# A change to a kernel

A Trainium2 kernel in raw Bass. Each change is traced through the code before it is run; then its result is given, and at the end why.

## The inputs

From the reference program:

~~~python
D_MODEL = 1024
BATCH = 1
SEQ = 512
DEPTH = 1
ROPE_THETA = 500000.0
EPS = 1e-6
Q_BLOCK = 128
NEG = -1e30
MLA_HEADS = 8
MLA_NOPE = 64
MLA_ROPE = 32
MLA_QK = MLA_NOPE + MLA_ROPE
MLA_V = 64
MLA_Q_LORA = 768
MLA_KV_LORA = 256
NSA_HEADS = 8
NSA_KV_GROUPS = 2
NSA_REP = NSA_HEADS // NSA_KV_GROUPS
NSA_HEAD = 64
NSA_ROT = NSA_HEAD // 4
CMP_LEN = 32
CMP_STRIDE = 16
CMP_HIDDEN = 256
SEL_LEN = 64
SEL_TOP = 8
SEL_Q_BLOCK = 64
WINDOW = 256
N_NSA_BRANCH = 3
FORCE_BONUS = 1e4
KV_W = NSA_KV_GROUPS * NSA_HEAD
N_BRANCH = 2
D_FF = -(-8 * D_MODEL // (3 * 256)) * 256
N_MOD = 6
IN_SIZES = (MLA_Q_LORA, MLA_KV_LORA, MLA_ROPE, NSA_HEADS * NSA_HEAD,
            KV_W, KV_W, KV_W, KV_W, KV_W, KV_W,
            NSA_HEADS * N_NSA_BRANCH, D_MODEL, D_MODEL)
D_IN = sum(IN_SIZES)
DEPTH_2 = 2
HEAD_DIM = 64
N_HEADS = D_MODEL // HEAD_DIM
N_HEADS_A = N_HEADS // 4
N_HEADS_B = N_HEADS // 4
N_HEADS_C = N_HEADS - N_HEADS_A - N_HEADS_B
WIDTH_A = N_HEADS_A * HEAD_DIM
def setup_inputs(seed=0):
    out = dict(first_inputs(seed))
    for name, value in second_inputs(seed + 1).items():
        if name != "x":
            out[name + "_2"] = value
    return out
def setup_inputs(seed=0):
    import zlib
    import numpy as np
    out = dict(_drawn_inputs(seed))
    spreads = {}
    factors = {'norm1_gain': 8.0,
     'mla_q_a_gain': 8.0,
     'mla_kv_a_gain': 8.0,
     'mla_q_gain': 8.0,
     'mla_k_gain': 8.0,
     'nsa_q_gain': 8.0,
     'nsa_kc_gain': 8.0,
     'nsa_ks_gain': 8.0,
     'nsa_kw_gain': 8.0,
     'cmp_pos_k': 8.0,
     'cmp_w1_k': 3.048,
     'cmp_w2_k': 3.172,
     'cmp_pos_v': 4.097,
     'norm2_gain': 7.092,
     'g_mix_2': 2.992,
     'lambda_k1_2': 4.108,
     'lambda_q2_2': 2.84,
     'g_diff_2': 42.848,
     'g_ffn_2': 7.945,
     'conv_b_2': 15.498,
     'g_final_2': 22.924}
    for name, (base, spread) in spreads.items():
        noise = np.random.default_rng([zlib.crc32(name.encode()), seed]).standard_normal(out[name].shape)
        drawn = base * np.exp(spread * noise) if base else spread * noise
        out[name] = __import__('jax').numpy.asarray(drawn.astype(out[name].dtype))
    for name, factor in factors.items():
        out[name] = (out[name] * factor).astype(out[name].dtype)
    return out
~~~

## The kernel

This version passes the check below. Parts that the changes do not touch are left out, as marked.

~~~python
import math
from contextlib import ExitStack
import numpy as np
import concourse.bass as bass
from concourse import mybir
D_MODEL, SEQ = 1024, 512
P = 128
KD = D_MODEL // P
TT = SEQ // P
LAYERS = 2
MLA_HEADS, MLA_NOPE, MLA_ROPE, MLA_V = 8, 64, 32, 64
MLA_QK = MLA_NOPE + MLA_ROPE
Q_LORA, KV_LORA = 768, 256
HEADS, GROUPS, HD = 8, 2, 64
REP = HEADS // GROUPS
ROT = HD // 4
# ... lines 17 to 21 left out
D_FF = 2816
FB = D_FF // P
SLAB, PIECE = 2048, 512
# ... lines 25 to 31 left out
DIFF = 32
N_IN, N_TAIL, N_QB, N_KVB, N_GATE, N_OM, N_ON, N_WOUT = 8, 2, 3, 1, 8, 2, 2, 4
N_UP, N_DOWN, N_IN2 = D_FF // 128, FB // 2, 12
# ... lines 35 to 38 left out
HALVED = N_UP - 4
OPERAND = {"M1": "A11", "M5": "S1", "M4": "A22", "M6": "S2", "M2": "A12", "M3": "S4", "M7": "S3"}
RING = 8
class Products:
    def __init__(self, n_slabs):
        self.order = []
# ... lines 45 to 53 left out
        self.at = {p: j for j, p in enumerate(self.order)}
        total = len(self.order)
        self.slot = [j % RING for j in range(total - 4)] + [4, 5, 6, 7]
        self.before, held = [], {}
        for j, slot in enumerate(self.slot):
            self.before.append(held.get(slot))
            held[slot] = j
        self.after = {before: j for j, before in enumerate(self.before) if before is not None}
        self.free = [max(held[0], held[1]), max(held[2], held[3])]
        self.done, self.pool_low, self.dve_low = [], [], []
        done = pool = vec = 0
        for what, _ in self.order:
            done += what != "M4"
            vec += OPERAND[what] in ("S1", "S4")
            pool += OPERAND[what] in ("A11", "S2", "A12", "S3")
            self.done.append(done)
# ... lines 70 to 92 stand in the diff
        return self.highs + 7 * n + SEVEN.index(what) + 1
    def low(self, n, what):
        if what in ("M5", "V", "M3"):
            order = ("M5", "V", "M3") if n else ("M5", "M3", "V")
            return self.dve_lows + 3 * n + order.index(what) + 1
        return self.pool_lows + 4 * n + {"M1": 1, "M6": 2, "M2": 3, "M7": 4}[what]
    def used(self, n, what):
        return self.done + 6 * n + SEVEN.index(what) + 1
    def gate_slab(self, n):
        return self.up + PLAIN + 2 * n
# ... lines 103 to 108 stand in the diff
                  ("conv_w", LAYERS * 3 * 2 * FB), ("conv_b", LAYERS * 2 * FB)):
# ... lines 110 to 128 left out
def build(nc, xT_d, slabs_d, ada_d, c_d, cols_d, rows_d, consts_d, strips_d, pos_d, cpos_d,
# ... lines 130 to 132 left out
    ds = bass.ds
    ctx = ExitStack()
    with ctx:
        def sb(name, shape, dt=f32):
            return ctx.enter_context(nc.sbuf_tensor(name, shape, dt))
        def sem(name):
            return ctx.enter_context(nc.semaphore(name))
        xT = sb("xT", [P, KD, SEQ])
        raw = sb("raw", [P, 2, SLAB])
        w_hi = sb("w_hi", [P, 2, SLAB], f32r)
        w_lo = sb("w_lo", [P, 2, SLAB], f32r)
        aux = sb("aux", [P, 2, D_MODEL])
# ... lines 145 to 160 left out
        def at(name, offset, shape, dt=f32):
            n = 4 * int(np.prod(shape[1:]))
            assert offset + n <= arena_size, (name, offset + n)
            return nc.alloc_sbuf_tensor_at(name, shape, dt, offset=arena_at + offset)
# ... lines 165 to 229 left out
        f_hi = at("f_hi", 0, [P, KD, SEQ], f32r)
        f_lo = at("f_lo", 16384, [P, KD, SEQ], f32r)
        a_hi = at("a_hi", 32768, [P, FB, SEQ], f32r)
        a_lo = at("a_lo", 77824, [P, FB, SEQ], f32r)
        u_hi = at("u_hi", 86016, [P, KD, SEQ], f32r)
# ... lines 235 to 248 left out
        z2 = at("z2", 32768, [P, 6, TT, 512])
        t4 = at("t4", 81920, [P, KD + 1, SEQ])
        T2 = at("T2", 0, [P, 16, SEQ])
        T2a = at("T2a", 57344, [P, 8, SEQ])
        T2b = aux[:].rearrange("p a (b s) -> p (a b) s", s=SEQ)
# ... lines 254 to 260 stand in the diff
        tok = stats[:, 248:252]
# ... lines 262 to 265 left out
        PS = ctx.enter_context(nc.psum_tensor("PS", [P, 8, 512], f32))
# ... lines 267 to 288 left out
        eps_c = small[:, 0:1]
# ... lines 290 to 298 left out
        slab_loaded = [sem("slab_loaded0"), sem("slab_loaded1")]
        hi_done, slab_split, slab_used = sem("hi_done"), sem("slab_split"), sem("slab_used")
# ... lines 301 to 304 left out
        x_ready, sq_ready, mean_ready, root_ready = sem("x_ready"), sem("sq_ready"), sem("mean_ready"), sem("root_ready")
        pair_ready, squares_folded = sem("pair_ready"), sem("squares_folded")
        part_ready, part_hi, part_low = sem("part_ready"), sem("part_hi"), sem("part_low")
        banks_drained, bank_done, bank_free = sem("banks_drained"), sem("bank_done"), sem("bank_free")
        rotated, lam_summed = sem("rotated"), sem("lam_summed")
# ... lines 310 to 316 stand in the diff
        angles_ready, trig_ready = sem("angles_ready"), sem("trig_ready")
# ... lines 318 to 334 left out
# ... lines 335 to 341 stand in the diff
# ... lines 342 to 346 left out
        w_summed, op_hi, op_pool_low, op_dve_low = sem("w_summed"), sem("op_hi"), sem("op_pool_low"), sem("op_dve_low")
        op_used, snapped = sem("op_used"), sem("snapped")
        c11_taken, c12_taken, c21_taken, c22_taken = (sem("c11_taken"), sem("c12_taken"), sem("c21_taken"),
# ... lines 350 to 355 stand in the diff
        F_HALVED = N_UP - HALVED
# ... lines 357 to 385 left out
        def gate_of(f):
            if f < PLAIN:
                half, b = f // 2 % 2, f % 2
# ... lines 389 to 394 stand in the diff
# ... lines 395 to 472 left out
        def _(pool):
# ... lines 474 to 499 left out
            def layer_low(layer, ct):
# ... lines 501 to 503 left out
                def low(n, what):
                    pool.wait_ge(op_hi, ct.high(n, what))
                    return nc.gpsimd.tensor_tensor(pair_ring(w_lo, ct, n, what), pair_operand(ct, n, what),
                                                   pair_ring(w_hi, ct, n, what).bitcast(f32), ALU.subtract)
# ... lines 508 to 518 left out
                for n in range(PAIRS):
# ... lines 520 to 530 left out
                    if n + 1 < PAIRS:
                        for what in ("M1", "M6", "M2"):
                            low(n + 1, what).then_inc(op_pool_low, 1)
                for a, b in ((0, 512), (512, 1024), (1024, 1536), (1536, 2048)):
                    pool.wait_ge(op_hi, ct.highs + 7 * PAIRS + (1 if b < 2048 else 2))
                    last = nc.gpsimd.tensor_tensor(w_lo[:, g, a:b], raw[:, g, a:b], w_hi[:, g, a:b].bitcast(f32),
                                                   ALU.subtract)
                last.then_inc(slab_split, 1)
# ... lines 539 to 544 stand in the diff
                    if name in ("S1", "S4"):
                        continue
                    if name == "A22":
                        pool.wait_ge(w_summed, 4 * n + 4)
                    pool.wait_ge(op_hi, j + 1)
# ... lines 550 to 555 left out
                def low(j):
                    pool.wait_ge(piece_hi, 4 * n + j + 1)
                    nc.gpsimd.tensor_tensor(w_lo[:, n, cuts[j]], raw[:, n, cuts[j]], w_hi[:, n, cuts[j]].bitcast(f32),
                                            ALU.subtract).then_inc(piece_split, 1)
# ... lines 560 to 634 left out
            for n in [mlp0] + [mlp0 + N_UP + N_DOWN + layer * PER_LAYER + first for layer in range(LAYERS)
                               for first in (0, N_IN2 + N_WOUT)]:
                run(at, n)
                at = n + 2
# ... lines 639 to 644 stand in the diff
                    whole_low(n + 2)
# ... lines 646 to 648 left out
                    pool.wait_ge(op_hi, len(PRODUCTS.order) + 2)
# ... lines 650 to 659 left out
            def __init__(self):
                self.meets = self.slab = self.drain = self.norms = self.bank = 0
                self.tile = self.value = self.map = self.pair = self.acopies = self.dcopies = 0
                self.turn = self.turn_a = self.turn_d = self.part = self.ffn = self.conv = 0
                self.x = self.free = self.pairs = self.roots = self.mixes = self.folds = 0
# ... lines 665 to 676 left out
        M_SLOTS, P_SLOTS, PT_SLOTS, P_PAIRS = 2, 4, 3, 8
# ... lines 678 to 823 left out
        def turn_split(src, hi, lo, n, gains=None):
# ... lines 825 to 833 left out
        def _(pe):
# ... lines 835 to 891 left out
            def squares_mean(t, bank):
                at_.folds += 1
# ... lines 894 to 927 stand in the diff
                wh, wl = slab_view(w_hi, slot, nk, n), slab_view(w_lo, slot, nk, n)
                steps = ([(k, b) for b in order for k in range(nk)] if order
# ... lines 930 to 1030 left out
            def gates():
# ... lines 1032 to 1036 left out
                for q in range(4):
                    pe.wait_ge(banks_drained, at_.drain + q + 1)
# ... lines 1039 to 1041 left out
            def early_pair(base, layer):
# ... lines 1043 to 1049 stand in the diff
            def up_pairs(layer):
                ct = COUNTS[layer]
                base, par = at_.slab, at_.slab % 2
                ready = part_waits()
# ... lines 1054 to 1430 left out
            for layer in range(LAYERS):
# ... lines 1432 to 1442 left out
                def head_turns(k):
                    if k == 2:
                        pe.wait_ge(banks_drained, drained5)
                    for n in {2: (0, 1), 3: (2, 3), 4: (4, 5), 5: (6,), 6: (7,)}.get(k, ()):
# ... lines 1447 to 1453 stand in the diff
# ... lines 1454 to 1506 left out
        def _(act):
# ... lines 1508 to 1525 left out
            def high_parts(t, hi, shift=None):
                for k in range(KD):
# ... lines 1528 to 1530 left out
                    else:
                        A(hi[:, k, :], t[:, k, :], ACT.Identity, bias=shift[:, k:k + 1]).then_inc(part_hi, 1)
                at_.part += KD
            def gained(t, hi, gain):
                A(small[:, 8:9], eps_c, ACT.Sqrt)
                for k in range(KD):
# ... lines 1537 to 1561 stand in the diff
                        act.wait_ge(turned, at_.turn + n + 1)
                    for dst, scale in acts:
                        A(dst, PS[0:w, n % 8, :], ACT.Copy, scale=scale).then_inc(turned_act, 1)
# ... lines 1565 to 1629 left out
            def take(c, bank0, n):
                act.wait_ge(slab_used, n)
                A(z[:, c, :, :], PS[:, bank0:bank0 + 4, :], ACT.Copy).then_inc(banks_drained, 1)
# ... lines 1633 to 1772 left out
            def early_parts(t, gain, third):
                A(small[:, 8:9], eps_c, ACT.Sqrt)
# ... lines 1775 to 1781 stand in the diff
                act.wait_ge(mean_ready, at_.norms)
                at_.roots += 1
                A(t[:, KD, :], PS[:, 4, :], ACT.Sqrt, bias=eps_c).then_inc(root_ready, 1)
# ... lines 1785 to 1878 left out
            def mlp(layer):
# ... lines 1880 to 1907 left out
                def high(n, what):
                    j = SEVEN.index(what)
                    if n == 0 and j < 4:
                        act.wait_ge(slab_used, ct.up + PLAIN - 1)
                    elif what == "M2":
                        act.wait_ge(slab_used, ct.gate_slab(n - 1) + 1)
                    else:
                        act.wait_ge(op_used, ct.used(n - 1, SEVEN[j + 3]) if j < 4 else ct.used(n, SEVEN[j - 4]))
                    name = OPERAND[what]
                    if name[0] == "S":
                        act.wait_ge(w_summed, ct.sums + 4 * n + {"S1": 2, "S2": 2, "S4": 3, "S3": 4}[name])
                    else:
                        act.wait_ge(slab_loaded[g], 16 * (ct.gate_slab(n) // 2) + 16)
                    A(pair_ring(w_hi, ct, n, what), pair_operand(ct, n, what), ACT.Copy).then_inc(op_hi, 1)
                def snap(n, what, dst):
                    act.wait_ge(op_used, ct.used(n, what))
                    A(dst, PS[:, 6 if what == "M5" else 4, 0:256], ACT.Copy).then_inc(snapped, 1)
# ... lines 1925 to 1990 left out
                for f in range(2, FB):
                    if f >= 4 and f % 2 == 0:
                        act.wait_ge(slab_used, ct.up + N_UP + f // 2 - 1)
# ... lines 1994 to 1996 left out
# ... lines 1997 to 2003 stand in the diff
# ... lines 2004 to 2043 left out
        def _(dve):
# ... lines 2045 to 2047 left out
            def then(_ins):
                dve.drain()
# ... lines 2050 to 2074 left out
            def banks(use):
                for b in range(8):
                    if b < 7:
                        dve.wait_ge(bank_done, at_.bank + b + 1)
                    else:
                        dve.wait_ge(slab_used, at_.slab)
                    use(b)
# ... lines 2082 to 2098 stand in the diff
                    last = V.tensor_tensor(into, PS[:, 5, :], t[:, k, :], ALU.add)
# ... lines 2100 to 2129 left out
                if folded:
                    fold(3, 6)
                    fold(4, 6)
# ... lines 2133 to 2138 stand in the diff
                                               scalar=0.0, op0=ALU.mult, op1=ALU.add, accum_out=tok[:, tt:tt + 1])
                        dve.drain()
# ... lines 2141 to 2149 stand in the diff
                        dve.wait_ge(turned, at_.turn + n + 1)
                    for dst, scale in dves:
                        V.tensor_scalar(dst, PS[0:w, n % 8, :], scale, None, ALU.mult).then_inc(turned_dve, 1)
# ... lines 2153 to 2540 left out
                def sums(n):
                    w = slab_blocks(n)
                    a11, a12, a21, a22 = (w[:, k:k + 4, f:f + 128] for f in (0, 128) for k in (0, 4))
                    s1, s2, s3, s4 = (sum_of(i, n) for i in (1, 2, 3, 4))
                    dve.wait_ge(slab_loaded[(HALVED0 + n) % 2], 16 * ((HALVED0 + n) // 2) + 16)
                    dve.drain()
                    then(V.tensor_tensor(s1, a21, a22, ALU.add).then_inc(w_summed, 1))
                    if n > 0:
                        dve.wait_ge(op_pool_low, PRODUCTS.pool_low[PRODUCTS.at["M6", n - 1]])
                    then(V.tensor_tensor(s2, s1, a11, ALU.subtract).then_inc(w_summed, 1))
                    V.tensor_tensor(s4, a12, s2, ALU.subtract).then_inc(w_summed, 1)
                    if n > 0:
                        dve.wait_ge(op_pool_low, PRODUCTS.pool_low[PRODUCTS.at["M7", n - 1]])
                    V.tensor_tensor(s3, a11, a21, ALU.subtract).then_inc(w_summed, 1)
                def low(what, n):
                    j = PRODUCTS.at[what, n]
                    dve.wait_ge(op_hi, j + 1)
                    V.tensor_tensor(ring_slot(w_lo, j), operand(j), ring_slot(w_hi, j).bitcast(f32), ALU.subtract
                                    ).then_inc(op_dve_low, 1)
                def used(what, n):
                    dve.wait_ge(op_used, PRODUCTS.done[PRODUCTS.at[what, n]])
# ... lines 2562 to 2620 left out
            def mlp(layer):
# ... lines 2622 to 2635 left out
                def product(f):
                    dve.wait_ge(silu_ready, ct.feats + f + 1)
                    V.tensor_tensor(a_all[:, f, :], gate_of(f)[2], tv, ALU.mult).then_inc(prod_ready, 1)
# ... lines 2639 to 2652 left out
                def low(n, what):
                    dve.wait_ge(op_hi, ct.high(n, what))
                    V.tensor_tensor(pair_ring(w_lo, ct, n, what), pair_operand(ct, n, what),
                                    pair_ring(w_hi, ct, n, what).bitcast(f32), ALU.subtract).then_inc(op_dve_low, 1)
                def take(n, what, bank, half, q, signal):
                    dve.wait_ge(op_used, ct.used(n, what))
                    if what == "M3":
                        dve.wait_ge(snapped, ct.snaps + 3 * n + 3)
                    to = g_all[:, n % 2, half, q:q + 256]
                    V.tensor_tensor(to, PS[:, bank, 0:256], to, ALU.add).then_inc(signal, 1)
# ... lines 2663 to 2717 left out
                residual(N_DOWN, t4 if following < LAYERS else t3, None,
                         col("mix", following * KD, KD) if following < LAYERS else None)
            mlp_halves()
# ... lines 2721 to 2730 stand in the diff
                        rotate(x[:, :, :, 0:half], x[:, :, :, half:2 * half], trig[:, 0, :, f1:f1 + 8:step],
                               trig[:, 1, :, f1:f1 + 8:step], rope_2, TT * n * half)
                    dve.drain().then_inc(rotated, 1)
                    if chunk == 3:
                        for i, (a, b) in enumerate((("lq1", "lk1"), ("lq2", "lk2"))):
                            then(V.tensor_tensor_reduce(out=lam_junk[:], in0=row(a, layer * DIFF, DIFF),
# ... lines 2737 to 2742 stand in the diff
                    _, _, _, dves = two_turns[n]
# ... lines 2744 to 2819 left out
    first = np.concatenate([qn, kc, vc, ks, vs, cq, ckv], 1)
# ... lines 2821 to 2830 left out
    for layer in range(LAYERS):
# ... lines 2832 to 2871 left out
    parts = {"ident": np.eye(P), "mean": np.full((P, P), 1.0 / D_MODEL),
             "freq": np.broadcast_to(freq, (P, N_FREQ)), "rowvalid": token >= ends[0],
             "cmask": np.where(ends <= token[:, :, None], 0.0, NEG).reshape(P, -1),
             "causal": np.where(dist >= 0, 0.0, NEG)}
    return np.concatenate([np.asarray(parts[n], np.float32) for n in CONSTS], 1)
~~~

## The check

Each version is built for the chip and then run in the instruction-level simulator with its race detector on. The run must end, and the outputs must be finite and agree with the reference within bounds. A version can fail by a data race, a semaphore race, a deadlock, NaN or inf, wrong values, a read of memory that it has not written, or a refusal by the build. The simulator fills memory that was never written with NaN and refuses most reads of bytes that still belong to an earlier tile.

## Change 1, to the kernel above

~~~diff
--- before.py
+++ after.py
@@ -70,23 +70,24 @@
             self.pool_low.append(pool)
             self.dve_low.append(vec)
 PRODUCTS = Products(HALVED)
-PAIRS, PLAIN = 8, 6
+PAIRS, PLAIN, IN_HALVED = 8, 6, 4
 SEVEN = ("M1", "M5", "M6", "M2", "M3", "M7", "M4")
 class PairCounts:
     def __init__(self, layer):
         self.up = (N_IN + N_TAIL + N_QB + N_KVB + N_GATE + N_OM + N_ON + N_WOUT + N_UP + N_DOWN
                    + layer * PER_LAYER + N_IN2 + N_WOUT)
-        self.sums = 4 * HALVED + 4 * PAIRS * layer
-        self.highs = len(PRODUCTS.order) + 2 + (7 * PAIRS + 2) * layer
-        self.pool_lows = PRODUCTS.pool_low[-1] + 4 * PAIRS * layer
-        self.dve_lows = PRODUCTS.dve_low[-1] + 1 + 3 * PAIRS * layer
-        self.done = PRODUCTS.done[-1] + 6 * PAIRS * layer
-        self.taken = HALVED + PAIRS * layer
-        self.snaps = 3 * HALVED + 3 * PAIRS * layer
+        inputs = IN_HALVED * (1 + layer)
+        self.sums = 4 * HALVED + 4 * PAIRS * layer + 4 * inputs
+        self.highs = len(PRODUCTS.order) + 2 + (7 * PAIRS + 2) * layer + 7 * inputs + 4 * (1 + layer)
+        self.pool_lows = PRODUCTS.pool_low[-1] + 4 * PAIRS * layer + 3 * inputs
+        self.dve_lows = PRODUCTS.dve_low[-1] + 1 + 3 * PAIRS * layer + 3 * inputs
+        self.done = PRODUCTS.done[-1] + 6 * PAIRS * layer + 5 * inputs
+        self.taken = HALVED + PAIRS * layer + inputs
+        self.snaps = 3 * HALVED + 3 * PAIRS * layer + 4 * inputs
         self.feats = FB * layer
         self.first = (PLAIN + PAIRS) * layer
         self.split_parts = FB * (1 + layer)
-        self.whole_hi = self.up + PLAIN - HALVED - 1 - layer
+        self.whole_hi = self.up + PLAIN - HALVED - 1 - layer - 10 * (1 + layer)
         self.parts = KD * 4 + 4 + (KD + 4) * layer
         self.slot = self.up % 2
     def high(self, n, what):
@@ -103,6 +104,33 @@
     def value_slab(self, n):
         return self.up + PLAIN + 2 * n + 1
 COUNTS = [PairCounts(layer) for layer in range(LAYERS)]
+IN_ORDER = ("M1", "M2", "M4", "M5", "M6", "M3", "M7")
+FORM = {"M4": 3, "M5": 2, "M6": 0, "M7": 1}
+class InputCounts:
+    def __init__(self, layer):
+        self.layer = layer
+        self.base = COUNTS[layer].up - N_IN2 - N_WOUT
+        self.slot = self.base % 2
+        self.highs = COUNTS[layer].highs - (7 * IN_HALVED + 4)
+        self.pool_lows = COUNTS[layer].pool_lows - 3 * IN_HALVED
+        self.dve_lows = COUNTS[layer].dve_lows - 3 * IN_HALVED
+        self.done = COUNTS[layer].done - 5 * IN_HALVED
+        self.snaps = COUNTS[layer].snaps - 4 * IN_HALVED
+        self.sums = COUNTS[layer].sums - 4 * IN_HALVED
+        self.taken = COUNTS[layer].taken - IN_HALVED
+    def slab(self, n, half):
+        return self.base + 2 + 2 * n + half
+    def high(self, n, what):
+        return self.highs + 7 * n + IN_ORDER.index(what) + 1
+    def low(self, n, what):
+        if what in ("M1", "M2", "M7"):
+            return self.pool_lows + 3 * n + ("M1", "M2", "M7").index(what) + 1
+        return self.dve_lows + 3 * n + ("M5", "M6", "M3").index(what) + 1
+    def used(self, n, what):
+        return self.done + 5 * n + ("M1", "M2", "M5", "M6", "M3").index(what) + 1
+    def snap(self, n, what):
+        return self.snaps + 4 * n + ("M1", "M4", "M5", "M6").index(what) + 1
+INPUTS = [InputCounts(layer) for layer in range(LAYERS)]
 COLS = {}
 for _name, _n in (("norm1", KD), ("norm2", KD), ("q_a", Q_LORA // P), ("kv_a", KV_LORA // P),
                   ("mix", LAYERS * KD), ("ffn", LAYERS * KD), ("final", KD), ("ada_b", N_ADA),
@@ -254,7 +282,13 @@
         ring_2 = at("ring_2", 81920, [P, 9, SEQ])
         ring_x = at("ring_x", 32768, [P, 4, SEQ])
         ring_y = at("ring_y", 116736, [P, 3, SEQ])
-        rope_2 = at("rope_2", 81920, [P, 4, 512])
+        rope_2 = at("rope_2", 114688, [P, 4, 512])
+        in_form = at("in_form", 65536, [P, KD, SEQ])
+        in_sums = [at(f"in_sum{i}", 49152 + 4096 * i, [P, 4, 256]) for i in range(4)]
+        ys_hi = [at(f"ys_hi{i}", 81920 + 8192 * i, [P, 4, 256], f32r) for i in range(4)]
+        ys_lo = [at(f"ys_lo{i}", 86016 + 8192 * i, [P, 4, 256], f32r) for i in range(4)]
+        in_s2, in_s3 = (aux[:, i, :].rearrange("p (k f) -> p k f", k=4) for i in (0, 1))
+        in_s4 = at("in_s4", 73728, [P, 4, 256])
         O2 = at("O2", 100352, [P, TT, D_MODEL])
         lam_junk = at("lam_junk", 120832, [P, DIFF])
         diag = at("diag", 116736, [P, P])
@@ -310,7 +344,7 @@
         diff_sq, diff_sum, diff_root, diff_ready = sem("diff_sq"), sem("diff_sum"), sem("diff_root"), sem("diff_ready")
         up_first, silu_ready, prod_ready = sem("up_first"), sem("silu_ready"), sem("prod_ready")
         gain_hi, gain_low = sem("gain_hi"), sem("gain_low")
-        tok_sum, tok_root, tok_inv = sem("tok_sum"), sem("tok_root"), sem("tok_inv")
+        tok_sum, tok_inv = sem("tok_sum"), sem("tok_inv")
         conv_started, conv_ready = sem("conv_started"), sem("conv_ready")
         heads_sq, heads_sum, heads_root = sem("heads_sq"), sem("heads_sum"), sem("heads_root")
         latents_sq, latents_sum, latents_root = sem("latents_sq"), sem("latents_sum"), sem("latents_root")
@@ -335,7 +369,7 @@
         mla_turned, mla_act, mla_dve = sem("mla_turned"), sem("mla_act"), sem("mla_dve")
         attended, combined = sem("attended"), sem("combined")
         lam_ready = sem("lam_ready")
-        early_hi, early_low, up_scaled = sem("early_hi"), sem("early_low"), sem("up_scaled")
+        up_scaled = sem("up_scaled")
         last_taken_act, last_taken_dve = sem("last_taken_act"), sem("last_taken_dve")
         turned = sem("turned")
         turned_act, turned_dve = sem("turned_act"), sem("turned_dve")
@@ -350,6 +384,8 @@
                                                       sem("c22_taken"))
         gates_silu, pair_done, b_hi_ready, b_low_ready = (sem("gates_silu"), sem("pair_done"), sem("b_hi_ready"),
                                                           sem("b_low_ready"))
+        in_formed, xt_sum, xt_pool, xt_hi = sem("in_formed"), sem("xt_sum"), sem("xt_pool"), sem("xt_hi")
+        xt_lo = sem("xt_lo")
         stored = sem("stored")
         UP0 = N_IN + N_TAIL + N_QB + N_KVB + N_GATE + N_OM + N_ON + N_WOUT
         HALVED0 = UP0 + N_UP - HALVED
@@ -389,6 +425,22 @@
                 return PS[:, 4 * half + b, :], PS[:, 4 * half + 2 + b, :], PS[:, 4 * half + b, :]
             n, b = divmod(f - PLAIN, 2)
             return g_all[:, n % 2, b, :], PS[:, b, :], PS[:, 2, :]
+        in_s1 = PS[:, 6:8, :].rearrange("p b (k f) -> p (b k) f", k=2)
+        def in_ring(t, ct, n, what):
+            slot = (2 * ct.slot + 7 * n + IN_ORDER.index(what)) % 4
+            return t[:, slot // 2, 1024 * (slot % 2):1024 * (slot % 2) + 1024].rearrange("p (k f) -> p k f", k=4)
+        def in_blocks(ct):
+            halves_ = [raw[:, slot, :].rearrange("p (k f) -> p k f", k=4) for slot in (ct.slot, 1 - ct.slot)]
+            return {f"A{r + 1}{c + 1}": halves_[c][:, :, 256 * r:256 * r + 256] for r in (0, 1) for c in (0, 1)}
+        def in_operand(ct, what):
+            name = OPERAND[what]
+            if name[0] == "S":
+                return {"S1": in_s1, "S2": in_s2, "S3": in_s3, "S4": in_s4[:]}[name]
+            return in_blocks(ct)[name]
+        def in_bank(n, what):
+            return {"M2": 4, "M4": 0, "M5": 1, "M3": 1}.get(what, 2 if n % 2 else 5)
+        def in_part(n, r, q, i):
+            return z2[:, 1 + n, 2 * q + i, 256 * r:256 * r + 256]
         def slab_blocks(n):
             return raw[:, (HALVED0 + n) % 2, :].rearrange("p (k f) -> p k f", k=KD)
         def halves_of(n):
@@ -539,6 +591,36 @@
                 own.skipped += 1
                 whole_low(ct.up + N_UP + 1, PIECE)
                 return ct.up + N_UP + 2
+            def input_low(ct):
+                def low(n, what):
+                    pool.wait_ge(op_hi, ct.high(n, what))
+                    return nc.gpsimd.tensor_tensor(in_ring(w_lo, ct, n, what), in_operand(ct, what),
+                                                   in_ring(w_hi, ct, n, what).bitcast(f32), ALU.subtract)
+                x3 = in_sums[FORM["M7"]]
+                pool.wait_ge(in_formed, KD * (ct.layer + 1))
+                nc.gpsimd.tensor_tensor(x3[:], in_form[:, 4:8, 256:512], in_form[:, 0:4, 256:512], ALU.subtract
+                                        ).then_inc(xt_pool, 1)
+                for n in range(IN_HALVED):
+                    low(n, "M1").then_inc(op_pool_low, 1)
+                    pool.wait_ge(w_summed, ct.sums + 4 * n + 4)
+                    pool.drain().then_inc(slab_split, 1)
+                    low(n, "M2").then_inc(op_pool_low, 1)
+                    low(n, "M4").then_inc(slab_split, 1)
+                    if n == 0:
+                        pool.wait_ge(xt_hi, 4 * ct.layer + 4)
+                        nc.gpsimd.tensor_tensor(ys_lo[FORM["M7"]][:], x3[:], ys_hi[FORM["M7"]][:].bitcast(f32),
+                                                ALU.subtract)
+                    low(n, "M7").then_inc(op_pool_low, 1)
+                for s in (0, 1):
+                    slot = (ct.slot + s) % 2
+                    for half in (0, 1):
+                        c = slice(1024 * half, 1024 * half + 1024)
+                        pool.wait_ge(op_hi, ct.highs + 7 * IN_HALVED + 2 * s + half + 1)
+                        last = nc.gpsimd.tensor_tensor(w_lo[:, slot, c], raw[:, slot, c], w_hi[:, slot, c].bitcast(f32),
+                                                       ALU.subtract)
+                    last.then_inc(slab_split, 1)
+                own.skipped += 2 * IN_HALVED + 2
+                return ct.base + N_IN2
             def halved_low():
                 for j, (what, n) in enumerate(PRODUCTS.order):
                     name = OPERAND[what]
@@ -639,6 +721,8 @@
                 for k in (n, n + 1):
                     split(k % 2, k, k // 2, piece=PIECE)
                 for layer, ct in enumerate(COUNTS):
+                    if n == INPUTS[layer].base:
+                        at = input_low(INPUTS[layer])
                     if n == ct.up:
                         at = layer_low(layer, ct)
                 if n == mlp0:
@@ -894,34 +978,78 @@
                 pe.wait_ge(squares_folded, at_.folds)
                 nc.tensor.matmul(PS[:, bank, :], mean_w, t[:, 7, :], start=True, stop=True).then_inc(mean_ready, 1)
                 at_.norms += 1
-            def input_tokens(hi, lo, n_chunks, t, inside):
-                low0 = KD * (at_.mixes)
+            def input_halves(ct, t, inside):
+                low0, base, layer = 2 * KD * ct.layer, at_.slab, ct.layer
                 def ready(k):
                     pe.wait_ge(gain_low, low0 + k + 1)
-                def between(k):
-                    if k == 1:
+                def first_banks(tt):
+                    pe.wait_ge(x_ready, at_.x + tt + 1)
+                def last_banks(tt):
+                    if tt == 0:
+                        pe.wait_ge(c11_taken, ct.taken + IN_HALVED)
+                    if tt == 1:
+                        pe.wait_ge(banks_drained, at_.drain + IN_HALVED)
+                def mean(k):
+                    if k == 3:
                         squares_mean(t, 4)
-                def drained(tt):
-                    pe.wait_ge(x_ready, at_.x + tt + 1)
-                def two(i, first, last=False):
-                    for par in (0, 1):
-                        if not first:
-                            pe.wait_ge(banks_drained, 2 * i + (at_.drain + par - 1))
-                        elif par:
-                            pe.wait_ge(tok_sum, at_.mixes + 1)
-                        for s in (0, 1):
-                            pe.wait_ge(slab_split, 4 * i + (at_.slab + 2 * par + s + 1))
-                            slab_tokens((at_.slab + s) % 2, hi, lo, 4 * s, 4, 512, 4 * par, 1, s == 0, s == 1,
-                                        ready if first and par == 0 else None,
-                                        drained if first and s == par == 0 else None,
-                                        between if first and s == 1 and par == 0 else
-                                        (lambda k: inside(4 * s + k)) if last and par else None)
-                two(0, True)
-                with pe.Fori(1, n_chunks // 2 - 1) as i:
-                    two(i, False)
-                two(n_chunks // 2 - 1, False, True)
-                at_.slab += 2 * n_chunks
-                at_.drain += n_chunks - 1
+                def product(n, what):
+                    if what == "M4":
+                        pe.wait_ge(slab_split, ct.slab(n, 1) + 1)
+                    elif what in ("M1", "M2", "M7"):
+                        pe.wait_ge(op_pool_low, ct.low(n, what))
+                    else:
+                        pe.wait_ge(op_dve_low, ct.low(n, what))
+                    if n == 0 and what in ("M4", "M5", "M6"):
+                        pe.wait_ge(xt_lo, 3 * layer + {"M4": 1, "M5": 2, "M6": 3}[what])
+                    if what == "M1" and n > 0:
+                        pe.wait_ge(banks_drained, at_.drain + n)
+                    if what == "M2":
+                        if n == 0:
+                            pe.wait_ge(tok_sum, layer + 1)
+                        else:
+                            pe.wait_ge(c11_taken, ct.taken + n)
+                    if what == "M4":
+                        if n == 0:
+                            pe.wait_ge(banks_drained, at_.drain + 1)
+                        else:
+                            pe.wait_ge(snapped, ct.snap(n - 1, "M4"))
+                    if what == "M5":
+                        if n == 0:
+                            pe.wait_ge(banks_drained, at_.drain + 1)
+                        else:
+                            pe.wait_ge(c12_taken, ct.taken + n)
+                    if what in ("M6", "M3", "M7"):
+                        pe.wait_ge(snapped, ct.snap(n, {"M6": "M1", "M3": "M5", "M7": "M6"}[what]))
+                    bank, first = in_bank(n, what), what in ("M1", "M2", "M4", "M5")
+                    wh, wl = in_ring(w_hi, ct, n, what), in_ring(w_lo, ct, n, what)
+                    for i in (0, 1):
+                        out = PS[:, bank, 256 * i:256 * i + 256]
+                        for k in range(4):
+                            ts = slice(128 * i, 128 * i + 128)
+                            if what in FORM:
+                                xh, xl = ys_hi[FORM[what]][:, k, ts], ys_lo[FORM[what]][:, k, ts]
+                            else:
+                                k0, q0 = {"M1": (0, 0), "M2": (4, 0), "M3": (4, 256)}[what]
+                                ts = slice(q0 + 128 * i, q0 + 128 * i + 128)
+                                xh, xl = f_hi[:, k0 + k, ts], f_lo[:, k0 + k, ts]
+                            nc.tensor.matmul(out, xh, wh[:, k, :], start=first and i == k == 0, stop=False,
+                                             skip_group_check=True)
+                            nc.tensor.matmul(out, xh, wl[:, k, :], start=False, stop=False, skip_group_check=True)
+                            last = nc.tensor.matmul(out, xl, wh[:, k, :], start=False, stop=k == 3, skip_group_check=True)
+                    last.then_inc(slab_used if what in ("M4", "M7") else op_used, 1)
+                for s in (0, 1):
+                    pe.wait_ge(slab_split, base + s + 1)
+                    slab_tokens((base + s) % 2, f_hi, f_lo, 4 * s, 4, 512, 0, 1, s == 0, s == 1, ready,
+                                first_banks if s == 0 else None, mean if s == 0 else None)
+                for n in range(IN_HALVED):
+                    for what in IN_ORDER:
+                        product(n, what)
+                for s in (0, 1):
+                    pe.wait_ge(slab_split, base + N_IN2 - 1 + s)
+                    slab_tokens((base + s) % 2, f_hi, f_lo, 4 * s, 4, 512, 4, 1, s == 0, s == 1, None,
+                                last_banks if s == 0 else None, lambda k: inside(4 * s + k))
+                at_.slab += N_IN2
+                at_.drain += 1 + IN_HALVED
                 at_.mixes += 1
             def slab_features(slot, nk, n, hi_k, lo_k, bank_of, start, stop, ready=None, bank_ready=None,
                               order=None, banks_signal=False, after=None, first_signal=None):
@@ -1043,7 +1171,7 @@
                 def bank_free_of(b):
                     pe.wait_ge(x_ready, at_.x + b + 1)
                 feature_slab_fill(base % 2, 0, base, u_hi, u_lo,
-                                  lambda k: pe.wait_ge(early_low, KD * layer + k + 1), up_first, bank_free_of)
+                                  lambda k: pe.wait_ge(gain_low, KD * (2 * layer + 1) + k + 1), up_first, bank_free_of)
                 squares_mean(t3, 4)
                 at_.x += KD
                 feature_slab_fill((base + 1) % 2, 1, base + 1, u_hi, u_lo, None, up_first)
@@ -1447,7 +1575,7 @@
                         if n > 3:
                             two_turned(n - 3)
                         two_transpose(n, n % 4)
-                input_tokens(f_hi, f_lo, 6, t4, head_turns)
+                input_halves(INPUTS[layer], t4, head_turns)
                 at_.x += KD
                 at_.turn += len(two_turns)
                 at_.turn_a, at_.turn_d = a0 + counts[-1][0], d0 + counts[-1][1]
@@ -1537,25 +1665,82 @@
                     act.wait_ge(x_ready, at_.x + k + 1)
                     A(PS[:, 5, :] if k == 5 else t[:, k, :], xT[:, k, :], ACT.Square).then_inc(sq_ready, 1)
                     A(hi[:, k, :], xT[:, k, :], ACT.Copy, scale=gain[:, k:k + 1]).then_inc(gain_hi, 1)
+                for k in range(KD):
+                    A(in_form[:, k, :], xT[:, k, :], ACT.Copy, scale=gain[:, k:k + 1]).then_inc(in_formed, 1)
                 at_.x += KD
                 at_.norms += 1
                 at_.mixes += 1
+            def input_halves(ct):
+                layer = ct.layer
+                def form_high(what, ready, n):
+                    act.wait_ge(ready, n)
+                    A(ys_hi[FORM[what]][:], in_sums[FORM[what]][:], ACT.Copy).then_inc(xt_hi, 1)
+                def high(n, what):
+                    name = OPERAND[what]
+                    if name[0] == "S":
+                        act.wait_ge(w_summed, ct.sums + 4 * n + {"S1": 2, "S2": 2, "S4": 3, "S3": 4}[name])
+                    else:
+                        m = ct.slab(n, 0 if name == "A11" else 1)
+                        act.wait_ge(slab_loaded[m % 2], 16 * (m // 2) + 16)
+                    A(in_ring(w_hi, ct, n, what), in_operand(ct, what), ACT.Copy).then_inc(op_hi, 1)
+                def last_high(s, half):
+                    m, c = ct.base + N_IN2 - 2 + s, slice(1024 * half, 1024 * half + 1024)
+                    act.wait_ge(slab_loaded[m % 2], 16 * (m // 2) + 16)
+                    A(w_hi[:, m % 2, c], raw[:, m % 2, c], ACT.Copy).then_inc(op_hi, 1)
+                def snap(n, what, r, q):
+                    for i in (0, 1):
+                        last = A(in_part(n, r, q, i), PS[:, in_bank(n, what), 256 * i:256 * i + 256], ACT.Copy,
+                                 scale=tok[:, 2 * q + i:2 * q + i + 1])
+                    last.then_inc(snapped, 1)
+                form_high("M4", xt_sum, 3 * layer + 3)
+                form_high("M5", xt_sum, 3 * layer + 3)
                 act.wait_ge(tok_sum, at_.mixes)
-                A(tok, tok, ACT.Sqrt, bias=eps_c).then_inc(tok_root, 1)
-            def evacuate_one(dst, c, bank0):
+                A(tok, tok, ACT.Sqrt, bias=eps_c).then_inc(root_ready, 1)
+                act.wait_ge(slab_used, ct.base + 1)
+                high(0, "M1")
+                high(0, "M2")
+                form_high("M6", xt_sum, 3 * layer + 3)
+                form_high("M7", xt_pool, layer + 1)
+                act.wait_ge(slab_used, ct.base + 2)
+                high(0, "M4")
+                act.wait_ge(tok_inv, at_.mixes)
                 for tt in range(TT):
-                    last = A(dst(c, tt), PS[:, bank0 + tt, :], ACT.Copy, scale=tok[:, tt:tt + 1])
+                    last = A(z2[:, 0, tt, :], PS[:, tt, :], ACT.Copy, scale=tok[:, tt:tt + 1])
                 last.then_inc(banks_drained, 1)
-            def evacuate(dst, n_chunks):
-                act.wait_ge(tok_inv, at_.mixes)
-                with act.Fori(0, n_chunks // 2) as i:
-                    for par in (0, 1):
-                        act.wait_ge(slab_used, 4 * i + (at_.slab + 2 * par + 2))
-                        evacuate_one(dst, 2 * i + par, 4 * par)
-                if n_chunks % 2:
-                    act.wait_ge(slab_used, at_.slab + 2 * n_chunks)
-                    evacuate_one(dst, n_chunks - 1, 0)
-                at_.slab += 2 * n_chunks
+                high(0, "M5")
+                for n in range(IN_HALVED):
+                    final = n == IN_HALVED - 1
+                    act.wait_ge(op_used, ct.used(n, "M1"))
+                    snap(n, "M1", 0, 0)
+                    high(n, "M6")
+                    act.wait_ge(op_used, ct.used(n, "M2"))
+                    high(n, "M3")
+                    act.wait_ge(slab_used, ct.slab(n, 0) + 1)
+                    snap(n, "M4", 1, 0)
+                    high(n, "M7")
+                    act.wait_ge(op_used, ct.used(n, "M5"))
+                    snap(n, "M5", 1, 1)
+                    if final:
+                        last_high(0, 0)
+                    else:
+                        high(n + 1, "M1")
+                    act.wait_ge(op_used, ct.used(n, "M6"))
+                    snap(n, "M6", 0, 1)
+                    if final:
+                        last_high(0, 1)
+                    else:
+                        high(n + 1, "M2")
+                    act.wait_ge(op_used, ct.used(n, "M3"))
+                    if final:
+                        last_high(1, 0)
+                    else:
+                        high(n + 1, "M4")
+                    act.wait_ge(slab_used, ct.slab(n, 1) + 1)
+                    if final:
+                        last_high(1, 1)
+                    else:
+                        high(n + 1, "M5")
+                at_.slab += N_IN2 - 2
             def turn(items):
                 for n, (_, w, acts, _) in enumerate(items):
                     if acts:
@@ -1775,7 +1960,7 @@
                 for k in range(KD):
                     act.wait_ge(x_ready, at_.x + k + 1)
                     A(PS[:, 5, :] if k == 5 else t[:, k, :], xT[:, k, :], ACT.Square).then_inc(sq_ready, 1)
-                    A(u_hi[:, k, :], xT[:, k, :], ACT.Copy, scale=gain[:, k:k + 1]).then_inc(early_hi, 1)
+                    A(u_hi[:, k, :], xT[:, k, :], ACT.Copy, scale=gain[:, k:k + 1]).then_inc(gain_hi, 1)
                 at_.x += KD
                 at_.norms += 1
                 whole_high(third)
@@ -1997,7 +2182,7 @@
             act.dma_start(strip2[:], strips_d[1]).then_inc(strip_loaded, 16)
             for layer in range(LAYERS):
                 gained(t4, f_hi, col("mix", layer * KD, KD))
-                evacuate(lambda c, tt: z2[:, ds(c, 1), tt, :], 5)
+                input_halves(INPUTS[layer])
                 act.wait_ge(lam_summed, layer + 1)
                 A(small[:, 4:6], small[:, 4:6], ACT.Exp).then_inc(lam_ready, 1)
                 turn0 = at_.turn
@@ -2082,17 +2267,17 @@
                 at_.bank += 7
             def residual(n, t, factor=None, gained=None, early=None, layer=None):
                 at_.slab += n
-                low0 = KD * at_.mixes
+                low0 = 2 * KD * at_.mixes
                 def gained_low(k):
                     dve.wait_ge(gain_hi, low0 + k + 1)
                     V.scalar_tensor_tensor(out=f_lo[:, k, :], in0=xT[:, k, :], scalar=gained[:, k:k + 1],
                                            in1=f_hi[:, k, :].bitcast(f32), op0=ALU.mult, op1=ALU.subtract
                                            ).then_inc(gain_low, 1)
                 def early_part(k):
-                    dve.wait_ge(early_hi, KD * layer + k + 1)
+                    dve.wait_ge(gain_hi, KD * (2 * layer + 1) + k + 1)
                     V.scalar_tensor_tensor(out=u_lo[:, k, :], in0=xT[:, k, :], scalar=early[:, k:k + 1],
                                            in1=u_hi[:, k, :].bitcast(f32), op0=ALU.mult, op1=ALU.subtract
-                                           ).then_inc(early_low, 1)
+                                           ).then_inc(gain_low, 1)
                 folded = gained is not None or early is not None
                 def fold(k, n, into=PS[:, 5, :]):
                     dve.wait_ge(sq_ready, KD * at_.norms + n)
@@ -2133,6 +2318,19 @@
                     fold(6, 7)
                     fold(7, 8, t[:, 7, :]).then_inc(squares_folded, 1)
                 if gained is not None:
+                    b11, b12, b21, b22 = (in_form[:, k:k + 4, q:q + 256] for k in (0, 4) for q in (0, 256))
+                    x2, _, x1, x4 = in_sums
+                    def form_low(what):
+                        V.tensor_tensor(ys_lo[FORM[what]][:], in_sums[FORM[what]][:], ys_hi[FORM[what]][:].bitcast(f32),
+                                        ALU.subtract).then_inc(xt_lo, 1)
+                    dve.wait_ge(in_formed, KD * (at_.mixes + 1))
+                    then(V.tensor_tensor(x1[:], b12, b11, ALU.subtract).then_inc(xt_sum, 1))
+                    then(V.tensor_tensor(x2[:], b22, x1[:], ALU.subtract).then_inc(xt_sum, 1))
+                    V.tensor_tensor(x4[:], b21, x2[:], ALU.subtract).then_inc(xt_sum, 1)
+                    dve.wait_ge(xt_hi, 4 * at_.mixes + 1)
+                    form_low("M4")
+                    dve.wait_ge(xt_hi, 4 * at_.mixes + 2)
+                    form_low("M5")
                     dve.wait_ge(mean_ready, at_.norms + 1)
                     for tt in range(TT):
                         V.tensor_tensor_reduce(out=diag[:], in0=PS[:, 4, 128 * tt:128 * tt + 128], in1=ident, scale=1.0,
@@ -2141,9 +2339,12 @@
                     dve.drain().then_inc(tok_sum, 1)
                     at_.norms += 1
                     at_.mixes += 1
-                    dve.wait_ge(tok_root, at_.mixes)
+                    at_.roots += 1
+                    dve.wait_ge(root_ready, at_.roots)
                     V.reciprocal(tok, tok)
                     dve.drain().then_inc(tok_inv, 1)
+                    dve.wait_ge(xt_hi, 4 * at_.mixes - 1)
+                    form_low("M6")
             def turn(items):
                 for n, (_, w, _, dves) in enumerate(items):
                     if dves:
@@ -2721,10 +2922,10 @@
             for layer in range(LAYERS):
                 at_.slab += N_IN2
                 drained = N_IN // 2 + 1 + N_GATE + 5 * layer
-                for chunk, parts in enumerate((((0, 8, DIFF), (256, 8, DIFF)), ((256, 4, HD),), ((0, 4, HD),),
-                                               ((0, 8, HD),), ((0, 8, HD),))):
-                    dve.wait_ge(banks_drained, drained + chunk + 1)
-                    for a, n, d in parts:
+                ct = INPUTS[layer]
+                chunk_parts = (((0, 8, DIFF), (256, 8, DIFF)), ((256, 4, HD),), ((0, 4, HD),), ((0, 8, HD),), ((0, 8, HD),))
+                def rope(chunk):
+                    for a, n, d in chunk_parts[chunk]:
                         x = z2[:, chunk, :, a:a + n * d].rearrange("p t (h d) -> p t h d", d=d)
                         half, step = d // 8, (2 if d == DIFF else 1)
                         f1 = MLA_ROPE // 2
@@ -2737,6 +2938,55 @@
                                                         in1=row(b, layer * DIFF, DIFF), scale=1.0, scalar=0.0,
                                                         op0=ALU.mult, op1=ALU.add, accum_out=small[:, 4 + i:5 + i]))
                         dve.drain().then_inc(lam_summed, 1)
+                def sums(n, last):
+                    blocks = in_blocks(ct)
+                    if last:
+                        if n > 0:
+                            dve.wait_ge(op_pool_low, ct.low(n - 1, "M7"))
+                        V.tensor_tensor(in_s3, blocks["A11"], blocks["A21"], ALU.subtract).then_inc(w_summed, 1)
+                        return
+                    for m in (ct.slab(n, 0), ct.slab(n, 1)):
+                        dve.wait_ge(slab_loaded[m % 2], 16 * (m // 2) + 16)
+                    dve.drain()
+                    then(V.tensor_tensor(in_s1, blocks["A21"], blocks["A22"], ALU.add).then_inc(w_summed, 1))
+                    then(V.tensor_tensor(in_s2, in_s1, blocks["A11"], ALU.subtract).then_inc(w_summed, 1))
+                    if n == 0:
+                        dve.wait_ge(xt_pool, layer + 1)
+                    V.tensor_tensor(in_s4[:], blocks["A12"], in_s2, ALU.subtract).then_inc(w_summed, 1)
+                def low(n, what):
+                    dve.wait_ge(op_hi, ct.high(n, what))
+                    V.tensor_tensor(in_ring(w_lo, ct, n, what), in_operand(ct, what),
+                                    in_ring(w_hi, ct, n, what).bitcast(f32), ALU.subtract).then_inc(op_dve_low, 1)
+                def take(n, what, r, q):
+                    for i in (0, 1):
+                        to = in_part(n, r, q, i)
+                        last = V.scalar_tensor_tensor(out=to, in0=PS[:, in_bank(n, what), 256 * i:256 * i + 256],
+                                                      scalar=tok[:, 2 * q + i:2 * q + i + 1], in1=to, op0=ALU.mult,
+                                                      op1=ALU.add)
+                    return last
+                sums(0, False)
+                sums(0, True)
+                for n in range(IN_HALVED):
+                    low(n, "M5")
+                    if n == 0:
+                        dve.wait_ge(banks_drained, drained + 1)
+                    rope(n)
+                    low(n, "M6")
+                    dve.wait_ge(op_used, ct.used(n, "M2"))
+                    dve.wait_ge(snapped, ct.snap(n, "M1"))
+                    take(n, "M2", 0, 0).then_inc(c11_taken, 1)
+                    low(n, "M3")
+                    if n + 1 < IN_HALVED:
+                        sums(n + 1, False)
+                        sums(n + 1, True)
+                    dve.wait_ge(op_used, ct.used(n, "M3"))
+                    dve.wait_ge(snapped, ct.snap(n, "M6"))
+                    take(n, "M3", 0, 1).then_inc(c12_taken, 1)
+                    dve.wait_ge(slab_used, ct.slab(n, 1) + 1)
+                    take(n, "M7", 1, 1).then_inc(c22_taken, 1)
+                    take(n, "M7", 1, 0).then_inc(c21_taken, 1)
+                    dve.drain().then_inc(banks_drained, 1)
+                rope(IN_HALVED)
                 counts = turned_counts(two_turns)
                 turn0 = at_.turn
                 def two_taken(n):
~~~

### Trace

1. Hunks in order.
- `PairCounts` shifts its offsets by `inputs = 4*(1+layer)`; new `InputCounts`.
- Arena: `rope_2` moves to 114688; `in_form`, `in_sums`, `ys_hi`, `ys_lo`, `in_s4` are added; `in_s2`, `in_s3` lie in `aux`.
- Semaphores: `tok_root`, `early_hi`, `early_low` go; `in_formed`, `xt_sum`, `xt_pool`, `xt_hi`, `xt_lo` come.
- Helpers: `in_s1` in banks 6-7, `in_ring`, `in_blocks`, `in_bank`, `in_part`.
- Pool: `input_low` and its dispatch.
- PE: `input_halves` replaces `input_tokens`; the early wait moves to `gain_low`.
- ACT: `in_form` copies, `input_halves`; the early inc moves to `gain_hi`.
- DVE: form sums and lows in `residual`, `root_ready` for tok, `rope`, `sums`, `low`, `take`.

2. Algebra. S1=A21+A22, S2=S1-A11, S4=A12-S2, S3=A11-A21; x1=B12-B11, x2=B22-x1, x4=B21-x2, x3=B22-B12. The generator order gives b11=(k0,q0), b12=(k0,q256), b21, b22, as named. `x2, _, x1, x4 = in_sums` puts x2 at 0, x1 at 2, x4 at 3; `FORM` gives M6 0, M7 1, M5 2, M4 3, which matches. M6 and M7 accumulate on M1's bank, M3 on M5's. Results: C11=M1+M2; C12=(M1+M6)+(M5+M3); C21=M4+(M1+M6+M7); C22=M5+(M1+M6+M7). With x4 as B21-x2 the sign of M4 is plus, so all four are right. M2 reads f rows 4..7 at tokens 0, M3 rows 4..7 at tokens 256: B21 and B22.

3. Offsets. Layer 0 `inputs`=4: highs adds 28+4, and `InputCounts` subtracts 32. Layer 1 adds 56+8, leaving 32 from input 0. done 5, pool 3, dve 3, snaps 4, sums 4 per n agree with the increments coded. Issue orders: ACT highs M1 M2 M4 M5, then M6 M3 M7 and the next M1 M2 M4 M5, equal to `IN_ORDER`; PE `op_used` M1 M2 M5 M6 M3; snaps M1 M4 M5 M6. All match their index functions. `slab_used`: two first slabs, then M4 and M7, so `slab(0,0)+1` = base+3 is M4 of n=0. `slab_split`: base+2 before, the drain gives +3, low M4 gives base+4 = `slab(0,1)+1`.

4. Ring of four. M1, M2 take the halves of `ct.slot` after `slab_used >= base+1`; M4, M5 the other after base+2. M6 reuses M1's place after `used(M1)`, M3 that of M2, M7 that of M4 after `slab(n,0)+1`, the next M1 that of M5, next M2 that of M6, next M4 that of M3, next M5 that of M7 after `slab(n,1)+1`. At n=3 index 28 mod 4 = 0, so `last_high(0,0)` lands in the first half of `ct.slot`, where slab base+10 belongs. Every overwrite has its wait.

5. May raw be freed early? `ct.slot` holds A11 and A21, last read on DVE by S3; pool waits `w_summed >= 4n+4` before the drain that counts `slab_split`. The other slot holds A12, A22; the M4 low is its last read. The loader's wait is left out; if it follows `slab_split`, both are safe.

6. PSUM banks. First slabs use 0-3, the mean 4, squares 5. M1 n=0 writes bank 5 after PE itself has waited `squares_folded`. M2 n=0 waits `tok_sum`, after DVE read bank 4. M4, M5 n=0 wait `at_.drain + 1`. M1 n=1 goes to bank 2, free at drain+1; M1 n=2 goes to bank 5, and its wait drain+2 is DVE's drain after the n=0 takes. M1 n=3 waits drain+3, n=1's takes. The last slab: bank 4 on `c11_taken + 4`, bank 5 on drain+4 (n=2 takes), banks 6-7 behind PE's wait for the n=3 M5 low.

7. Could ACT and DVE meet in banks 6-7? ACT reads S1 only at `w_summed` 2, after DVE's S2 has read it, and DVE's low waits `op_hi`. The next S1 write follows that low. Pool never takes S1, so it has no PSUM operand; S2 and the takes have one PSUM input each. Bank clearing: `start=first and i == k == 0` clears the bits once; columns 256.. then overwrite and accumulate, as the Trainium skill's PSUM page states for clear bits, and M6 adds while its bits stay set.

8. Arena in bytes. z2 is 32768..81920, 8192 per chunk. `in_sums` 49152..65536 are z2[2], z2[3]; `in_form` is z2[4], z2[5]; `in_s4` 73728..77824. Snap n=1 overwrites x2 and x3: PE's M1 n=1 comes after M7 n=0, which waited the pool M7 low issued behind `ys_lo[M7]`, and after M6 n=0, which waited `xt_lo`. Each Pool core takes its instructions in order, so that later completion covers the earlier subtract. `in_s4` over `in_form` rows 4-5: pool's x3 read is closed by `dve.wait_ge(xt_pool, layer + 1)`; the other readers are DVE itself.

9. `ys` against t4 (81920..100352). ys_hi0, ys_hi1 are written by ACT after `tok_sum`, hence after the folds and the mean matmul. ys_lo1 covers t4[7]; pool waits `xt_hi` 4, later still. ys_hi2 covers only t4[8], unused on this path in the printed lines. b_hi and b_lo are dead once the eighth `x_ready` has come, since DVE's bank 7 waits `slab_used`. `rope_2` ends at 122880, where a_lo also ends, so it fits; diag and lam_junk inside it are used by DVE alone.

10. DVE read-after-write. x4 then `form_low("M4")` has no drain, but `xt_hi` is raised only after `xt_sum` 3. S1 and S2 are drained through `then`. The takes read what ACT snapped: `snap M1` before (0,0), `snap M6` (fourth) before the rest. rope(n) for n>0 follows the drain that ended n-1; rope(0) waits `banks_drained`.

11. Deadlock, n=0. DVE's xt sums need ACT's `in_formed`; ACT's forms M4, M5 need `xt_sum`; tok_sum needs PE's mean at k=3 of the first slab, which needs that slab's `slab_split`, `x_ready`, `gain_low` and folds. ACT's Sqrt, DVE's reciprocal, then high M5. DVE's `sums(1, True)` waits the pool M7 low, which needs ACT high M7, which needs PE M4 and the snap: none needs a later DVE step. Middle trip n=2: M1 waits n=0's takes, already behind. At n=3 no sums follow, and PE's tail waits on pool lows fed by `last_high`. No cycle.

12. Shared counters. `gain_hi`/`gain_low` run 8 gained, 8 early per layer; waits 16*layer and 8*(2*layer+1) agree. `root_ready` is incremented by ACT alone and DVE adds one per use. `banks_drained`: ACT 1, then DVE 4, and DVE has waited for ACT's; the total of 5 agrees with `5*layer`. Other users of `root_ready` are left out. Semaphores grow by two net; the full list is left out, so the total cannot be formed.

13. Head turns use banks 0-3 after `drained5`; bank 0's last snap precedes PE's M7 n=3 through snap M6. Turn outputs into `aux` follow PE's M7, which waited pool's read of S3.

14. Nothing found fails. The riskiest access is ACT's snap over x2/x3 in z2[2], closed by PE's `op_pool_low` wait for M7 of n=0. Left over are the unseen loader, the semaphore total and rounding growth. The forecast is a pass.

Verdict before the run: it passes the check (chance of passing: 80 in 100).

### Result

The version passed the check. It also gave the right result on a Trainium2 chip.

## Why change 1 passed

A near version failed with a data race:

~~~text
PsumBankConflict: PSUM bank conflict (core 0): DVE READ(PS) and the earlier Activation READ(PS) both use PSUM bank 6, partitions 0-31, and nothing orders them: the earlier instruction is Activation instruction #640 and engine DVE is only synchronized with Activation instructions through #633.
Prior Instruction I-16713 : ACT Activation wait:S[w_summed]>=73 out=[dt.float32r@w_hi_set+1024:[[4096, 128], [1, 1024]]] in=[dt.float32@PS_set+3072:[[4096, 128], [1, 1024]], 0, 1, 0] func=ActivationFunctionType.Copy  update:S[op_hi]++1
[cut]
~~~

From that version to this one:

~~~diff
--- before.py
+++ after.py
@@ -1679,5 +1679,5 @@
                     name = OPERAND[what]
                     if name[0] == "S":
-                        act.wait_ge(w_summed, ct.sums + 4 * n + {"S1": 1, "S2": 2, "S4": 3, "S3": 4}[name])
+                        act.wait_ge(w_summed, ct.sums + 4 * n + {"S1": 2, "S2": 2, "S4": 3, "S3": 4}[name])
                     else:
                         m = ct.slab(n, 0 if name == "A11" else 1)
~~~

S1 is the one weight sum kept in PSUM: `in_s1 = PS[:, 6:8, :]`, banks 6 and 7. DVE writes it, reads it back to form S2 (`V.tensor_tensor(in_s2, in_s1, blocks["A11"], ALU.subtract).then_inc(w_summed, 1)`), and reads it again in `low(n, "M5")`. ACT reads it in `high(n, "M5")`. Two reads by different engines on one bank and quadrant still collide. The line that keeps them apart is ACT's wait, `{"S1": 2, "S2": 2, "S4": 3, "S3": 4}[name]`. The count reaches 2 only when S2 has completed, so DVE's first read, the one that forms S2, is over. DVE's later read waits `op_hi`, and the next S1 write follows that read in DVE's queue.

The near version has `"S1": 1`. Its message shows ACT waiting `w_summed` at 73, which is `ct.sums` = 4*18 = 72 plus 1, and reading `PS_set+3072`, the start of bank 6. At that count only S1 is complete, so S2's read may run beside ACT's copy. The message cuts off the DVE instruction, so S2 is its likely partner. The rule is in the message and also in the Trainium skill's PSUM page, which measured ScalarE reads against VectorE reads as raising `PSUM_COLLISION`. The near version on a chip: not run.

The trace in hindsight. The forecast was right. Step 7 decided it: "ACT reads S1 only at `w_summed` 2, after DVE's S2 has read it" is exactly the protection that the near version lacks. The last step ranked the snap over x2 and x3 as riskiest instead; that access is closed as stated. Recounting the offsets (32 per layer), ring places, bank waits, arena bytes and net semaphore change (five new, three removed). Step 5 rested on the unseen loader, step 12 partly on unseen users of `root_ready` and the unseen semaphore list. The pass settles these and the rounding doubt for this version; the correct chip run agrees.

To carry over. When a change places an intermediate in PSUM and two engines read it in one bank and quadrant, check that a wait separates the reads too: each read of that bank by the producer engine must either be covered by the consumer's count, which then covers more than the write, or itself wait for the consumer's read.
